# A change to a kernel

A Trainium2 kernel in raw Bass. Each change is traced through the code before it is run; then its result is given, and at the end why.

## The inputs

From the reference program:

~~~python
D_MODEL = 1024
BATCH = 1
SEQ = 512
DEPTH = 2
BLOCK_Q = 128
EPS = 1e-6
SB_HEADS = 8
SB_HEAD_DIM = 64
MLA_HEADS = 8
MLA_Q_LORA = 256
MLA_KV_LORA = 128
MLA_NOPE = 64
MLA_ROPE = 32
MLA_V = 64
ROPE_THETA = 10000.0
DSA_HEADS = 8
DSA_HEAD_DIM = 64
IDX_HEADS = 8
IDX_DIM = 32
TOPK_MAX = 256
REL_BUCKETS = 32
REL_MAX_DIST = 128
N_BRANCH = 3
BRANCH_WIDTH = 512
IN_SIZES = (SB_HEADS * SB_HEAD_DIM, SB_HEADS * SB_HEAD_DIM, SB_HEADS * SB_HEAD_DIM,
            MLA_Q_LORA, MLA_KV_LORA, MLA_ROPE,
            DSA_HEADS * DSA_HEAD_DIM, DSA_HEAD_DIM, DSA_HEAD_DIM,
            IDX_HEADS * IDX_DIM, IDX_DIM, IDX_HEADS,
            BRANCH_WIDTH, BRANCH_WIDTH, BRANCH_WIDTH,
            N_BRANCH * D_MODEL)
D_IN = sum(IN_SIZES)
kernel_name = 'hybrid_sb_mla_dsa_gated_block'
_gather_rows = jax.vmap(lambda a, i: a[i])
_drawn_inputs = setup_inputs
def setup_inputs(seed: int = 0) -> dict:
    key = jax.random.key(seed)
    ks = jax.random.split(key, 17)
    f32 = jnp.float32
    def nrm(k, shape, scale):
        return jax.random.normal(k, shape, f32) * scale
    def gain(k, shape):
        return 1.0 + 0.02 * jax.random.normal(k, shape, f32)
    x = jax.random.normal(ks[0], (BATCH, SEQ, D_MODEL), f32)
    offset = jax.random.randint(ks[1], (BATCH, 1), 0, 1024, dtype=jnp.int32)
    positions = offset + jnp.arange(SEQ, dtype=jnp.int32)[None, :]
    return {
        'x': x,
        'positions': positions,
        'norm_g': gain(ks[2], (DEPTH, D_MODEL)),
        'w_in': nrm(ks[3], (DEPTH, D_MODEL, D_IN), D_MODEL ** -0.5),
        'mla_q_norm_g': gain(ks[4], (DEPTH, MLA_Q_LORA)),
        'mla_kv_norm_g': gain(ks[5], (DEPTH, MLA_KV_LORA)),
        'mla_w_uq': nrm(ks[6], (DEPTH, MLA_Q_LORA, MLA_HEADS * (MLA_NOPE + MLA_ROPE)), MLA_Q_LORA ** -0.5),
        'mla_w_ukv': nrm(ks[7], (DEPTH, MLA_KV_LORA, MLA_HEADS * (MLA_NOPE + MLA_V)), MLA_KV_LORA ** -0.5),
        'mla_q_g': gain(ks[8], (DEPTH, MLA_NOPE + MLA_ROPE)),
        'mla_k_g': gain(ks[9], (DEPTH, MLA_NOPE + MLA_ROPE)),
        'dsa_q_g': gain(ks[10], (DEPTH, DSA_HEAD_DIM)),
        'dsa_k_g': gain(ks[11], (DEPTH, DSA_HEAD_DIM)),
        'rel_bias': nrm(ks[12], (REL_BUCKETS, DSA_HEADS), 0.5),
        'gate_b': nrm(ks[13], (DEPTH, N_BRANCH, D_MODEL), 0.02),
        'w_branch': nrm(ks[14], (DEPTH, N_BRANCH, BRANCH_WIDTH, D_MODEL), BRANCH_WIDTH ** -0.5),
        'w_out': nrm(ks[15], (DEPTH, D_MODEL, D_MODEL), D_MODEL ** -0.5),
    }
def setup_inputs(seed=0):
    import zlib
    import numpy as np
    out = dict(_drawn_inputs(seed))
    spreads = {}
    factors = {'norm_g': 3.956,
     'mla_q_norm_g': 8.0,
     'mla_kv_norm_g': 8.0,
     'mla_q_g': 8.0,
     'mla_k_g': 8.0,
     'dsa_q_g': 8.0,
     'dsa_k_g': 8.0,
     'gate_b': 8.0}
    for name, (base, spread) in spreads.items():
        noise = np.random.default_rng([zlib.crc32(name.encode()), seed]).standard_normal(out[name].shape)
        drawn = base * np.exp(spread * noise) if base else spread * noise
        out[name] = __import__('jax').numpy.asarray(drawn.astype(out[name].dtype))
    for name, factor in factors.items():
        out[name] = (out[name] * factor).astype(out[name].dtype)
    return out
~~~

## The kernel

This version passes the check below. Parts that the changes do not touch are left out, as marked.

~~~python
from contextlib import ExitStack
import math
import numpy as np
import concourse.bass as bass
from concourse import mybir
ALU = mybir.AluOpType
ACT = mybir.ActivationFunctionType
F32 = mybir.dt.float32
F32R = mybir.dt.float32r
BF16 = mybir.dt.bfloat16
I32 = mybir.dt.int32
AX_X = mybir.AxisListType.X
P = 128
D = 1024
S = 512
DEPTH = 2
KT = D // P
ST = S // P
HEADS = 8
# ... lines 20 to 27 left out
EPS = 1e-6
# ... lines 29 to 37 left out
SLAB = 264
# ... lines 39 to 42 left out
OFF = [P * (t * (t + 1) // 2) for t in range(ST)]
SOFF = [P * (t * ST - t * (t - 1) // 2) for t in range(ST)]
STRIPS = P * ST * (ST + 1) // 2
# ... lines 46 to 52 left out
def constants():
    r = np.arange(P)
    eye = np.eye(P)
# ... lines 56 to 73 left out
def slab_plan():
    plan = ["small", "ix_q", "sa_q0", "sa_q1", "sa_k0", "sa_k1", "sa_v0", "sa_v1",
            "ckv_dsk", "ds_q0", "ds_q1", "c_q", "uq", "ukv"]
# ... lines 77 to 82 left out
SLABS = slab_plan()
NS = len(SLABS)
SLAB_NO = {n: i for i, n in enumerate(SLABS)}
RAW, RING = 2, 2
N_SOFT = 2 * HEADS * ST
S_RING, T_RING = 2, 2
T_LAG, AV_LAG = 3, 5
# ... lines 90 to 95 stand in the diff
        self.sem, self.name, self.known = sem, name, known
        self.n, self.events = 0, {}
    def tick(self, *event, by=1):
        self.n += by
        self.events[event] = self.n
        return self.sem, by
    def at(self, *event):
        return self.sem, self.known[self.name][event] if self.name in self.known else 1
def build(nc, x, positions, norm_g, w_in, q_norm_g, kv_norm_g, w_uq, w_ukv, mla_q_g, mla_k_g,
          dsa_q_g, dsa_k_g, rel_bias, gate_b, w_branch, w_out, consts, out, bias_dram, known):
    signals = {}
    ctx = ExitStack()
    with ctx:
        def signal(name):
            signals[name] = Signal(ctx.enter_context(nc.semaphore(name)), name, known)
            return signals[name]
        arena_bytes = 207 * 1024
        arena_base = (nc.sbuf_base + 63) // 64 * 64
        ctx.enter_context(nc.sbuf_tensor("arena", [P, arena_bytes // 4], F32))
        base = arena_base
        cursor = [base]
        def place(name, shape, dt, at=None):
            size = int(np.prod(shape[1:])) * (2 if dt == BF16 else 4)
            size = (size + 31) // 32 * 32
            if at is None:
                at = cursor[0]
                cursor[0] += size
                assert cursor[0] <= base + arena_bytes, (name, cursor[0] - base)
            return nc.alloc_sbuf_tensor_at(name, shape, dt, offset=at), at + size
# ... lines 125 to 127 left out
        eye, suffix, all_later, ones, per_head, first_qk, big_eye_f, causal_f = (
# ... lines 129 to 136 left out
        gains = sb("gains", [P, DEPTH, N_GAINS + 3 * KT])
        stat = sb("stat", [P, 64])
        x_sb = sb("x_sb", [P, ST, D])
        h_hi = sb("h_hi", [P, KT, S], F32R)
        h_lo = sb("h_lo", [P, KT, S], F32R)
        raw = sb("raw", [P, RAW, KT * SLAB])
        w_hi = sb("w_hi", [P, RING, KT * SLAB], F32R)
# ... lines 144 to 151 stand in the diff
        ds_v = sb("ds_v", [P, ST, HD])
        ix_w = sb("ix_w", [P, ST, HEADS])
        score = sb("score", [P, STRIPS])
# ... lines 155 to 158 left out
        sa_v_at = cursor[0]
        sa_v = sb("sa_v", [P, ST, BW])
        q_head, at = place("q_head", [P, 2, S], F32, sa_q_at)
        k_head, at = place("k_head", [P, 2, S], F32, at)
        q_sq, at = place("q_sq", [P, S], F32, at)
        q_rs, at = place("q_rs", [P, S], F32, at)
        k_rs, at = place("k_rs", [P, S], F32, at)
        v_b = place("v_b", [P, ST, BW], F32, sa_v_at)[0]
        y_dsa = place("y_dsa", [P, 4, S], F32, sa_v_at)[0]
# ... lines 168 to 172 left out
        bias = place("bias", [P, 2, STRIPS], F32, lora_at)[0]
# ... lines 174 to 178 left out
        soft, at = place("soft", [P, 3, S], F32, tmp_at)
        sp, at = place("sp", [P, 2, STRIPS], F32, at)
        gain_row = place("gain_row", [P, D], F32, at)[0]
        stick_a, end = place("stick_a", [P, 2, S], F32, at)
        probs, at = place("probs", [P, PR, S], F32, tmp_at)
        probs_t, at = place("probs_t", [P, PTR, S], F32, at)
        ix_q, at = place("ix_q_sb", [P, 2, S], F32, tmp_at)
        ix_k, at = place("ix_k_sb", [P, S], F32, at)
        ix_relu, at = place("ix_relu", [P, 3, S], F32, at)
        cursor[0] = end
        assert cursor[0] <= base + arena_bytes, cursor[0] - base
        br_hi, at = place("br_hi", [P, 4, S], F32R, u_at)
        br_lo, at = place("br_lo", [P, 4, S], F32R, at)
        merged, at = place("merged", [P, KT, S], F32, at)
        assert at <= sa_v_at, (at, sa_v_at)
        gate, at = place("gate", [P, 4, S], F32, sa_v_at + 4 * S * 4)
# ... lines 195 to 200 stand in the diff
        edge = place("edge", [P, P], F32, u_at + 4096)[0]
        step = place("step", [P, 4, P // 4], F32, u_at + 8192)[0]
        step_f = place("step_w", [P, 32], F32, u_at + 10240)[0]
        prev_f = place("prev_w", [P, 32], F32, u_at + 11264)[0]
        reach = place("reach", [P, 8, S], F32, y_at)[0]
        bias_out = place("bias_out", [P, 2, S], F32, u_at + 12288)[0]
        ang = place("ang", [P, S], F32, u_at + 16384)[0]
        turns = place("turns", [P, S], F32, u_at + 18432)[0]
        bank = [ctx.enter_context(nc.psum_tensor(f"bank{i}", [P, S], F32)) for i in range(8)]
# ... lines 210 to 212 left out
        x_in = signal("x_in")
        setup_dve = signal("setup_dve")
        cos_done = signal("cos_done")
        reach_ready = signal("reach_ready")
        bias_mm = signal("bias_mm")
# ... lines 218 to 231 stand in the diff
        dense = signal("dense")
        act_evac = signal("act_evac")
        dve_evac = signal("dve_evac")
# ... lines 235 to 262 left out
        up_gated = signal("up_gated")
        merge = signal("merge")
        merged_hi = signal("merged_hi")
# ... lines 266 to 277 stand in the diff
        dense_tiles = (["ix_k", "k_pe"] + [f"nat{s}" for s in range(ST)] + ["ix_q0", "ix_q1"]
                       + [f"sa_q{j}" for j in range(4)] + [f"sa_k{j}" for j in range(4)]
                       + ["c_kv", "ds_k"] + [f"ds_q{j}" for j in range(4)] + ["c_q0", "c_q1"]
# ... lines 281 to 297 left out
        def hslab(name, kt, a, b, hi=True, width=2 * P):
            t = w_hi if hi else w_lo
            return t[:, SLAB_NO[name] % RING, kt * width + a:kt * width + b]
        def br_split(e, l, n, m):
# ... lines 302 to 305 left out
            e.copy(br_hi[:, m, :], yt).then_inc(*merged_hi.tick("br", n, m))
# ... lines 307 to 310 left out
        def _(sp_eng):
            e = sp_eng
            e.dma_start(mats[:], consts).then_inc(*consts_in.tick("mats", by=16))
            e.dma_start(pos_i[:], positions[0:1, :].to_broadcast([P, S])).then_inc(*pos_in.tick("pos", by=16))
            e.wait_ge(*setup_dve.at("steps_zero"))
            for qq in range(4):
                e.dma_start(step_f[32 * qq:32 * qq + 32, 8 * qq:8 * qq + 8], rel_bias).then_inc(*pos_in.tick("rb", qq, by=16))
                e.dma_start(prev_f[32 * qq + 1:32 * qq + 32, 8 * qq:8 * qq + 8],
                            rel_bias[0:BUCKETS - 1, :]).then_inc(*pos_in.tick("rbp", qq, by=16))
            for s in range(ST):
                e.dma_start(x_sb[:, s, :], x[0, s * P:(s + 1) * P, :]).then_inc(*x_in.tick("x", s, by=16))
            for G in range(S // 16):
                w = P * (G // 8 + 1)
                e.wait_ge(*bias_evac.at(G))
                e.dma_start(bias_dram[:, 16 * G:16 * G + 16, 0:w].rearrange("h q k -> q h k"),
                            bias_out[:, G % 2, 0:w]).then_inc(*bias_stored[G % 2].tick(G, by=16))
            def pieces(name, l):
                slot = raw[:, SLAB_NO[name] % RAW, :]
                wl = w_in[l].rearrange("(c p) n -> p c n", p=P)
                def cols(view, a, col, n):
                    return view[:, :, a:a + n], wl[:, :, col:col + n]
                v8 = slot[:, 0:KT * SLAB].rearrange("p (c n) -> p c n", c=KT)
                v256 = slot[:, 0:KT * 2 * P].rearrange("p (c n) -> p c n", c=KT)
                v512 = slot[:, 0:4 * S].rearrange("p (c n) -> p c n", c=4)
                if name == "small":
                    return ([cols(v8, 32 * i, COL["ix_k"], 32) for i in range(4)]
                            + [cols(v8, 128, COL["ds_v"], HD), cols(v8, 192, COL["k_pe"], 32),
                               cols(v8, 224, COL["k_pe"] + 16, 16), cols(v8, 240, COL["k_pe"], 16),
                               cols(v8, 256, COL["ix_w"], HEADS)])
                if name == "ckv_dsk":
                    return [cols(v256, 0, COL["c_kv"], P), cols(v256, P, COL["ds_k"], HD),
                            cols(v256, P + HD, COL["ds_k"], HD)]
                if name == "uq":
                    v = slot[:, 0:2 * 8 * P].rearrange("p (c h n) -> p c h n", c=2, h=HEADS)
                    src = w_uq[l].rearrange("(c p) (h n) -> p c h n", p=P, h=HEADS)
                    return [r for c in range(2) for r in (
                        (v[:, c, :, 0:QK], src[:, c, :, :]),
                        (v[:, c, :, QK:QK + 16], src[:, c, :, NOPE + 16:QK]),
                        (v[:, c, :, QK + 16:P], src[:, c, :, NOPE:NOPE + 16]))]
                if name == "ukv":
                    return [(slot[:, 0:HEADS * P], w_ukv[l])]
                if name.startswith("sa_v"):
                    j = int(name[-1])
                    return [(v512, wl[:, 4 * j:4 * j + 4, COL["sa_v"]:COL["sa_v"] + BW])]
                if name.startswith("up"):
                    n, half = int(name[2]), int(name[4])
                    return [(v512, w_branch[l, n].rearrange("(c p) n -> p c n", p=P)[:, :, half * S:(half + 1) * S])]
                if name.startswith("out"):
                    c, j = int(name[3]), int(name[5])
                    return [(v512, w_out[l].rearrange("(c p) n -> p c n", p=P)[:, 4 * j:4 * j + 4, c * S:(c + 1) * S])]
                if name[0] in "zg":
                    n, j = int(name[1]), int(name[3])
                    col = COL[name[0]] + n * (BW if name[0] == "z" else D) + 2 * P * j
                elif name in ("ix_q", "c_q"):
                    col = COL[name]
# ... lines 366 to 385 stand in the diff
                for h in range(HEADS):
                    if h >= 2:
                        e.wait_ge(*row_max.at(N_SOFT // 2 + 4 * (h - 2) + ST - 1))
                    else:
                        e.wait_ge(*dense.at(f"kh{HEADS - 1}"))
                    for t in range(ST):
                        e.dma_start(bias[:, h % 2, OFF[t]:OFF[t] + P * (t + 1)],
                                    bias_dram[h, t * P:(t + 1) * P, 0:P * (t + 1)]
# ... lines 394 to 400 stand in the diff
                e.dma_start(out[0, s * P:(s + 1) * P, :], x_sb[:, s, :]).then_inc(stored.sem, 16)
            e.wait_ge(stored.sem, 16 * ST)
        def slab_size(name):
            if name == "small":
                return KT * SLAB
            if name == "ukv":
                return HEADS * P
            return KT * 2 * P
        def last_use(name):
            if name == "small":
# ... lines 411 to 419 left out
            if name == "ukv":
# ... lines 421 to 423 left out
            if name.startswith("out"):
                return out_mm, (int(name[3]), int(name[5]), ST - 1)
# ... lines 426 to 430 left out
        def wait_ring_slot(e, name):
            s = SLAB_NO[name]
            if s >= RING:
                sig, event = last_use(SLABS[s - RING])
                e.wait_ge(*sig.at(*event))
# ... lines 436 to 442 stand in the diff
        def split_lo(e, name, part=None):
            s, n = SLAB_NO[name], slab_size(name)
            a, b = (0, n) if part is None else (part * n // 2, (part + 1) * n // 2)
            e.wait_ge(*hi_ready.at(name, part or 0))
            e.tensor_tensor(w_lo[:, s % RING, a:b], raw[:, s % RAW, a:b],
                            w_hi[:, s % RING, a:b].bitcast(F32), ALU.subtract).then_inc(*lo_signal(name).tick(name))
# ... lines 449 to 456 left out
        def _(pe):
            pe.wait_ge(*consts_in.at("mats"))
            for G in range(S // 16):
# ... lines 460 to 462 left out
                for g4 in range(4):
# ... lines 464 to 467 left out
                    mm.then_inc(*bias_mm.tick(g))
            meet(pe, 1)
            with pe.Fori(0, DEPTH) as l:
                def use(name):
                    pe.wait_ge(*lo_signal(name).at(name))
# ... lines 473 to 486 left out
                    b = tile_bank(tile)
                    return three(b[0:m, :], [(hslab(name, k, a, a + m, True, width), hslab(name, k, a, a + m, False, width),
                                              h_hi[:, k, :], h_lo[:, k, :]) for k in range(KT)])
# ... lines 490 to 505 stand in the diff
                    b = tile_bank(f"nat{s}")
                    q = slice(s * P, (s + 1) * P)
                    mm = three(b[:, 0:136], [(h_hi[:, k, q], h_lo[:, k, q], hslab("small", k, P, SLAB, True, SLAB),
                                              hslab("small", k, P, SLAB, False, SLAB)) for k in range(KT)])
                    mm.then_inc(*dense.tick(f"nat{s}"))
                use("ix_q")
# ... lines 512 to 521 left out
                for part in ("sa_q", "sa_k"):
                    for j in range(4):
                        if j % 2 == 0:
                            use(f"{part}{j // 2}")
                        project(f"{part}{j}", f"{part}{j // 2}", (j % 2) * P, P).then_inc(*dense.tick(f"{part}{j}"))
# ... lines 527 to 586 left out
                        pe.wait_ge(*act_evac.at(tile + "sq"))
# ... lines 588 to 610 left out
                ukv = [w[:, SLAB_NO["ukv"] % RING, 0:HEADS * P].rearrange("p (h n) -> p h n", h=HEADS) for w in (w_hi, w_lo)]
# ... lines 612 to 727 left out
                pe.wait_ge(*merge.at("lo", KT - 1))
                for c in range(2):
                    for j in range(2):
                        use(f"out{c}_{j}")
                        for s in range(ST):
                            if j == 0 and c == 1:
                                pe.wait_ge(*x_new.at(0, s))
                            elif j == 0 and s < 2:
# ... lines 736 to 738 left out
                            three(bank[2 + s][:, :],
                                  [(m_hi[:, 4 * j + k, q], m_lo[:, 4 * j + k, q], hslab(name, k, 0, S, True, S),
                                    hslab(name, k, 0, S, False, S)) for k in range(4)],
                                  start=j == 0, stop=j == 1).then_inc(*out_mm.tick(c, j, s))
# ... lines 743 to 748 stand in the diff
                                ).then_inc(*gains_in.tick(i, rows.start, by=16))
                column(0, slice(0, P), kv_norm_g)
                column(1, slice(0, P), q_norm_g[:, 0:P])
# ... lines 752 to 759 left out
                for ll in range(DEPTH):
                    for n in range(3):
                        e.dma_start(gains[:, ll, N_GAINS + 8 * n:N_GAINS + 8 + 8 * n],
                                    gate_b[ll, n].rearrange("(m p) -> p m", p=P)
                                    ).then_inc(*gains_in.tick("b", ll, n, by=16))
            e.wait_ge(*setup_dve.at("angle"))
            e.activation(ang[64:P, :], turns[64:P, :], ACT.Sin).then_inc(*cos_done.tick("sin"))
            for G in range(S // 16):
                w = P * (G // 8 + 1)
                e.wait_ge(*bias_mm.at(4 * G + 3))
                if G >= 2:
# ... lines 771 to 794 stand in the diff
                units = [(h, t) for h in range(HEADS) for t in range(1, ST)]
                for u, (h, t) in enumerate(units):
                    w = P * (t + 1)
# ... lines 798 to 800 left out
                    e.activation(ix_relu[:, u % 3, 0:w], bank[2 + u % 4][:, 0:w], ACT.Relu, scale=IDX_DIM ** -0.5
                                 ).then_inc(*ix_relu_done.tick(u))
                hi(3)
                nxt = 4
                for part, dst in (("sa_q", sa_q), ("sa_k", sa_k)):
                    for j in range(4):
                        e.wait_ge(*dense.at(f"{part}{j}"))
                        e.copy(dst[:, j, :], dbank(f"{part}{j}")[:, :]).then_inc(*act_evac.tick(f"{part}{j}"))
                        if j % 2:
                            hi(nxt)
                            nxt += 1
                hi(8)
                for s in range(ST):
                    e.wait_ge(*dense.at("sa_v", 1, s))
                    e.copy(sa_v[:, s, :], bank[2 + s][:, :]).then_inc(*act_evac.tick("sa_v", s))
                hi(9)
                def rs_of(tile, n, dst, scale=1.0):
                    e.wait_ge(*norm_sum.at(tile))
                    e.activation(dst, bank[NORM][:, :], ACT.Ln, bias=stat[:, 60:61], scale=1.0 / n
                                 ).then_inc(*act_evac.tick(tile + "ln"))
                    e.wait_ge(*act_evac.at(tile + "ln"))
                    b = 0.0 if scale == 1.0 else stat[:, 61:62] if scale == HD ** -0.5 else stat[:, 62:63]
                    e.activation(dst, dst, ACT.Exp, scale=-0.5, bias=b).then_inc(*act_evac.tick(tile + "rs"))
                units = [(h, kt) for h in range(HEADS) for kt in reversed(range(ST))]
                fill = ["c_kv", "ds_k", "ds_q0", "ds_q1", "ds_q2", "ds_q3", "c_q0", "c_q1"]
                for i in range(len(units) + 5):
                    if i < len(units):
# ... lines 828 to 830 left out
                        e.activation(v, v, ACT.Exp).then_inc(*stick_exp.tick("exp", i))
                        e.wait_ge(*stick_exp.at("exp", i))
                        e.activation(v, v, ACT.Ln, bias=1.0).then_inc(*stick_exp.tick("ln", i))
                    k = i // 4
                    if i % 4 == 1 and k < len(fill):
# ... lines 836 to 839 left out
                        e.activation(norm_sq[:, :], dbank(tile)[:, :], ACT.Square).then_inc(*act_evac.tick(tile + "sq"))
# ... lines 841 to 851 left out
                    if i == 4:
                        e.wait_ge(*dve_evac.at("c_kv"))
                        e.copy(ckv_hi[:, :], norm_out[:, :]).then_inc(*act_evac.tick("ckv_hi"))
                    if i == 33:
                        for c in range(2):
                            e.wait_ge(*dve_evac.at(f"c_q{c}"))
                            e.copy(cq_hi[:, c, :], cq_out[c][:, :]).then_inc(*act_evac.tick(f"cq_hi{c}"))
# ... lines 859 to 866 left out
                for s in range(ST):
# ... lines 868 to 870 left out
                    e.copy(v_b[:, s, :], dbank(f"v_b{s}")[:, :]).then_inc(*act_evac.tick(f"v_b{s}"))
                def sq_q(h):
                    e.wait_ge(*dense.at(f"qh{h}"))
                    e.activation(q_sq[:, :], dbank(f"qh{h}")[:, :], ACT.Square).then_inc(*act_evac.tick(f"qh{h}sq"))
# ... lines 875 to 888 left out
                def exp_of(u):
# ... lines 890 to 894 left out
                    dst = probs[:, u % PR, 0:w]
                    e.activation(dst, s_bank(u)[:, 0:w] if br == "mla" else dst, ACT.Exp, bias=stat[:, 16 + u % 4:17 + u % 4],
                                 accum_out=stat[:, 20 + u % 4:21 + u % 4]).then_inc(*probs_exp.tick(u))
# ... lines 898 to 902 left out
                for i in range(N_SOFT + AV_LAG + 1):
                    u = i - AV_LAG - 1
                    if 0 <= u and u % 8 == 7:
                        e.wait_ge(*pv_done.at("soft", u))
                        pair = u // 8
                        dst = y[:, 4 + pair, :] if pair < 4 else y_dsa[:, pair - 4, :]
                        e.copy(dst, bank[Y][:, :]).then_inc(*y_out["mla" if pair < 4 else "dsa"].tick(pair % 4))
# ... lines 910 to 921 left out
                    if 0 <= u < N_SOFT and soft_units[u][0] == "dsa":
# ... lines 923 to 925 left out
                        e.copy(probs_t[:, u % PTR, 0:w], t_bank(u)[:, 0:w]).then_inc(*probs_t_ready["dsa"].tick(u))
# ... lines 927 to 932 left out
                for n in range(3):
# ... lines 934 to 945 left out
                    for half in range(2):
                        for m in range(4):
# ... lines 948 to 952 left out
                            e.activation(gate[:, m, :], dbank(f"g{n}_{mm}")[:, :], ACT.Sigmoid,
                                         bias=gain[:, N_GAINS + g:N_GAINS + 1 + g]).then_inc(*gate_sig.tick(f"g{n}_{mm}"))
                            if m % 2:
                                hi(nxt)
                                nxt += 1
                        if n == 2:
                            for m in range(4 * half, 4 * half + 4):
                                e.wait_ge(*merge.at("sum", 16 + m))
                                e.copy(m_hi[:, m, :], merged[:, m, :]).then_inc(*merged_hi.tick(m))
# ... lines 962 to 971 stand in the diff
            e.memset(step_f[:, :], 0.0).then_inc(*setup_dve.tick("z0"))
            e.memset(prev_f[:, :], 0.0).then_inc(*setup_dve.tick("steps_zero"))
            e.memset(stat[:, 60:61], EPS).then_inc(*setup_dve.tick("c0"))
            e.memset(stat[:, 61:62], math.log(HD ** -0.5)).then_inc(*setup_dve.tick("c1"))
            e.memset(stat[:, 62:63], math.log(QK ** -0.5)).then_inc(*setup_dve.tick("c2"))
            e.wait_ge(*consts_in.at("mats"))
            e.tensor_copy(big_eye[:, :], big_eye_f).then_inc(*setup_dve.tick("be"))
            e.tensor_copy(causal[:, :], causal_f).then_inc(*setup_dve.tick("ca"))
            e.wait_ge(*pos_in.at("rbp", 3))
            e.tensor_copy(pos_f[:, :], pos_i[:, :]).then_inc(*setup_dve.tick("pos"))
            e.tensor_tensor(step_f[:, :], step_f[:, :], prev_f[:, :], ALU.subtract).then_inc(*setup_dve.tick("steps"))
            e.wait_ge(*setup_dve.at("steps"))
            for qq in range(4):
                r = slice(32 * qq, 32 * qq + 32)
                e.tensor_scalar(edge[r, :], pos_f[r, qq:S:4], thr[r, :], None, ALU.subtract).then_inc(*setup_dve.tick("edge", qq))
            hi_rows = slice(64, P)
            e.tensor_scalar(ang[hi_rows, :], pos_f[hi_rows, :], inv_freq[hi_rows, :], None, ALU.mult).then_inc(*setup_dve.tick("a0"))
            e.wait_ge(*setup_dve.at("a0"))
# ... lines 990 to 993 left out
            e.tensor_scalar(stat[hi_rows, 58:59], phase[hi_rows, :], 1.0 / tau, None, ALU.mult).then_inc(*setup_dve.tick("ph"))
            e.wait_ge(*setup_dve.at("ph"))
            magic = 1.5 * 2.0 ** 23
            e.tensor_scalar(turns[hi_rows, :], ang[hi_rows, :], 1.0 / tau, stat[hi_rows, 58:59], ALU.mult, ALU.add).then_inc(*setup_dve.tick("t0"))
            e.wait_ge(*setup_dve.at("t0"))
            e.tensor_scalar(turns[hi_rows, :], turns[hi_rows, :], magic, None, ALU.add).then_inc(*setup_dve.tick("t1"))
            e.wait_ge(*setup_dve.at("t1"))
            e.tensor_scalar(turns[hi_rows, :], turns[hi_rows, :], magic, None, ALU.subtract).then_inc(*setup_dve.tick("t2"))
            e.wait_ge(*setup_dve.at("t2"))
            for i, c in enumerate((c1, c2, c3)):
                e.scalar_tensor_tensor(ang[hi_rows, :], turns[hi_rows, :], -c, ang[hi_rows, :], ALU.mult, ALU.add
                                       ).then_inc(*setup_dve.tick("r", i))
                e.wait_ge(*setup_dve.at("r", i))
            e.tensor_scalar(ang[hi_rows, :], ang[hi_rows, :], phase[hi_rows, :], 3.1415925, ALU.add, ALU.min).then_inc(*setup_dve.tick("r3"))
            e.wait_ge(*setup_dve.at("r3"))
            e.tensor_scalar(turns[hi_rows, :], ang[hi_rows, :], -3.1415925, None, ALU.max).then_inc(*setup_dve.tick("angle"))
            e.wait_ge(*cos_done.at("sin"))
            e.tensor_scalar(cos_sin[hi_rows, :], ang[hi_rows, :], sign[hi_rows, :], None, ALU.mult).then_inc(*setup_dve.tick("cs"))
            for g in range(S // 4):
                w = P * (g // 32 + 1)
                if g >= 8:
                    e.wait_ge(*bias_mm.at(g - 8))
                e.tensor_scalar(reach[:, g % 8, 0:w], pos_f[:, 0:w], edge[:, g:g + 1], None, ALU.is_le
# ... lines 1017 to 1053 stand in the diff
                b = dbank("k_pe")
                e.scalar_tensor_tensor(k_rope[64:96, :], b[64:96, :], gain[64:96, 4:5], cos_sin[64:96, :],
                                       ALU.mult, ALU.mult).then_inc(*dve_evac.tick("kr0"))
                e.scalar_tensor_tensor(norm_out[64:96, :], b[96:P, :], gain[96:P, 4:5], cos_sin[96:P, :],
                                       ALU.mult, ALU.mult).then_inc(*dve_evac.tick("k_pe"))
                e.wait_ge(*dve_evac.at("k_pe"))
                e.tensor_tensor(k_rope[96:P, :], k_rope[64:96, :], norm_out[64:96, :], ALU.add).then_inc(*dve_evac.tick("kr1"))
                e.tensor_tensor(k_rope[64:96, :], k_rope[64:96, :], norm_out[64:96, :], ALU.add).then_inc(*dve_evac.tick("kr"))
                for s in range(ST):
# ... lines 1063 to 1065 left out
                    e.tensor_scalar(ix_w[:, s, :], b[:, P:P + HEADS], HEADS ** -0.5, None, ALU.mult
# ... lines 1067 to 1071 left out
                for u, (h, t) in enumerate(units):
                    w = P * (t + 1)
                    dst, src, wt = score[:, OFF[t]:OFF[t] + w], ix_relu[:, u % 3, 0:w], ix_w[:, t, h:h + 1]
                    e.wait_ge(*ix_relu_done.at(u))
                    if h == 0:
                        e.tensor_scalar(dst, src, wt, None, ALU.mult).then_inc(*score_sum.tick(u))
                    else:
                        e.wait_ge(*score_sum.at(u - 3))
                        e.scalar_tensor_tensor(dst, src, wt, dst, ALU.mult, ALU.add).then_inc(*score_sum.tick(u))
                for rnd in range(TOPK // 8):
                    for t in range(1, ST):
                        row, best = score[:, OFF[t]:OFF[t] + P * (t + 1)], stat[:, 32 + 8 * (t - 1):40 + 8 * (t - 1)]
# ... lines 1084 to 1087 left out
                        e.max(best, row).then_inc(*topk.tick("max", rnd, t))
                    for t in range(1, ST):
                        row, best = score[:, OFF[t]:OFF[t] + P * (t + 1)], stat[:, 32 + 8 * (t - 1):40 + 8 * (t - 1)]
                        e.wait_ge(*topk.at("max", rnd, t))
                        e.match_replace(row, best, row, TAKEN).then_inc(*topk.tick("replace", rnd, t))
# ... lines 1093 to 1104 left out
                for i in range(len(units) + 5):
# ... lines 1106 to 1116 left out
                    if 0 <= i - 1 < len(units):
# ... lines 1118 to 1120 left out
                        e.wait_ge(*stick_exp.at("ln", u))
                        if h >= 2:
                            e.wait_ge(*stick_sum.at(4 * (h - 2) + 3))
                        e.scalar_tensor_tensor(sp[:, h % 2, SOFF[kt]:SOFF[kt] + w], bank[2 + u % 4][:, 0:w], STICK_SCALE,
                                               soft[:, u % 3, 0:w], ALU.mult, ALU.max).then_inc(*stick_sp.tick(u))
                    k = i // 4
                    if i % 4 == 3 and k < len(fill) and fill[k] != "c_q0":
                        tile = fill[k]
                        e.wait_ge(*act_evac.at(tile + "rs"))
# ... lines 1130 to 1149 left out
                def head_k(h):
# ... lines 1151 to 1153 left out
                    e.scalar_tensor_tensor(k_head[0:NOPE, h % 2, :], dbank(f"kh{h}")[0:NOPE, :], gain[0:NOPE, 4:5],
                                           k_rs[0:NOPE, :], ALU.mult, ALU.mult).then_inc(*dve_evac.tick(f"kh{h}"))
                def inverse(u):
# ... lines 1157 to 1159 left out
                    e.reciprocal(stat[:, 24 + u % 4:25 + u % 4], stat[:, 20 + u % 4:21 + u % 4]).then_inc(*row_inv.tick(u))
                head_q(0)
                head_k(0)
                for i in range(N_SOFT + T_LAG):
                    if i < N_SOFT:
# ... lines 1165 to 1173 left out
                        else:
# ... lines 1175 to 1178 left out
                            e.tensor_tensor_reduce(out=probs[:, i % PR, 0:w], in0=s_bank(i)[:, 0:w],
                                                   in1=bias[:, h % 2, OFF[t]:OFF[t] + w], scale=1.0, scalar=TAKEN,
                                                   op0=ALU.add, op1=ALU.max, accum_out=top).then_inc(*row_max.tick("max", i))
                            e.wait_ge(*row_max.at("max", i))
                            e.tensor_scalar(negated, top, -1.0, None, ALU.mult).then_inc(*row_max.tick(i))
# ... lines 1184 to 1198 left out
                for n in range(3):
                    for m in range(4):
# ... lines 1201 to 1204 left out
                        e.tensor_tensor(zs, zs, dbank(tile)[:, :], ALU.mult).then_inc(*branch.tick(tile + "z"))
# ... lines 1206 to 1210 left out
                        e.tensor_tensor(yt, yt, zs, ALU.mult).then_inc(*branch.tick(tile + "y"))
                        e.wait_ge(*merged_hi.at("br", n, m))
                        e.tensor_tensor(br_lo[:, m, :], yt, br_hi[:, m, :].bitcast(F32), ALU.subtract
                                        ).then_inc(*branch.tick(tile + "lo"))
                    for half in range(2):
                        for m in range(4 * half, 4 * half + 4):
# ... lines 1217 to 1219 left out
                            if n == 0:
                                e.tensor_tensor(merged[:, m, :], gate[:, m % 4, :], b[:, :], ALU.mult).then_inc(*merge.tick("sum", ups))
                            else:
                                g = gate[:, m % 4, :]
                                e.tensor_tensor(g, g, b[:, :], ALU.mult).then_inc(*up_gated.tick(ups))
                                e.wait_ge(*up_gated.at(ups))
                                e.tensor_tensor(merged[:, m, :], merged[:, m, :], g, ALU.add).then_inc(*merge.tick("sum", ups))
                            ups += 1
                        if n == 2:
                            for m in range(4 * half, 4 * half + 4):
                                e.wait_ge(*merged_hi.at(m))
                                e.tensor_tensor(m_lo[:, m, :], merged[:, m, :], m_hi[:, m, :].bitcast(F32), ALU.subtract
                                                ).then_inc(*merge.tick("lo", m))
                for c in range(2):
                    for s in range(ST):
# ... lines 1235 to 1248 stand in the diff
                for t in range(1, ST):
                    e.wait_ge(*score_sum.at(n_ix - 4 + t))
                    d = score[:, OFF[t] + P * t:OFF[t] + P * (t + 1)]
                    e.affine_select(out=d, in_=d, pattern=[[-1, P]], compare_op=ALU.is_ge, fill=MASKED, base=0,
                                    channel_multiplier=1).then_inc(*score_masked.tick(t))
                for s in range(3, 10):
                    lo(s)
                units = [(h, kt) for h in range(HEADS) for kt in reversed(range(ST))]
                for i in range(len(units) + 4):
# ... lines 1258 to 1274 left out
                    if i == 34:
                        for c in range(2):
                            e.wait_ge(*act_evac.at(f"cq_hi{c}"))
                            e.tensor_tensor(cq_lo[:, c, :], cq_out[c][:, :], cq_hi[:, c, :].bitcast(F32), ALU.subtract
                                            ).then_inc(*pool_work.tick(f"c_q{c}lo"))
                def rope_k(h):
                    e.wait_ge(*act_evac.at(f"kh{h}rs"))
# ... lines 1282 to 1288 left out
                for i in range(N_SOFT + 1):
                    if i:
# ... lines 1291 to 1293 left out
                        e.tensor_scalar(probs[:, u % PR, 0:w], probs[:, u % PR, 0:w], stat[:, 24 + u % 4:25 + u % 4], 1.0,
                                        ALU.mult, ALU.mult).then_inc(*probs_normed.tick(u))
# ... lines 1296 to 1300 left out
                            e.wait_ge(*pool_work.at(f"kh{h + 1}rope"))
                    if i == SPLIT_Z:
                        lo(SLAB_NO["z0_0"])
# ... lines 1304 to 1309 stand in the diff
        "mla_q_g", "mla_k_g", "dsa_q_g", "dsa_k_g", "rel_bias", "gate_b", "w_branch", "w_out"]
def program(nc, arrays, known):
    args = [nc.dram_tensor(n, a.shape, mybir.dt.from_np(a.dtype), kind="ExternalInput").ap() for n, a in arrays.items()]
    out = nc.dram_tensor("out_dram", (1, S, D), F32, kind="ExternalOutput").ap()
# ... lines 1314 to 1325 left out
~~~

## The check

Each version is built for the chip and then run in the instruction-level simulator with its race detector on. The run must end, and the outputs must be finite and agree with the reference within bounds. A version can fail by a data race, a semaphore race, a deadlock, NaN or inf, wrong values, a read of memory that it has not written, or a refusal by the build. The simulator fills memory that was never written with NaN and refuses most reads of bytes that still belong to an earlier tile.

## Change 1, to the kernel above

~~~diff
--- before.py
+++ after.py
@@ -90,6 +90,7 @@
 DVE_SLABS = SLABS[10:14]
 PR, PTR = 4, 4
 SPLIT_Z = N_SOFT // 2 + 4
+FIRST_LOADS = 10
 N_GAINS = 7
 class Signal:
     def __init__(self, sem, name, known):
@@ -144,8 +145,6 @@
         w_lo = sb("w_lo", [P, RING, KT * SLAB], F32R)
         y_at = cursor[0]
         y = sb("y", [P, 8, S])
-        xn = place("xn", [P, 2, D], F32, y_at)[0]
-        x_sq = place("x_sq", [P, D], F32, y_at + 8192)[0]
         u_at = cursor[0]
         ds_q = sb("ds_q", [P, 4, S])
         ds_k = sb("ds_k", [P, S])
@@ -195,6 +194,8 @@
         z_sig, at = place("z_sig", [P, 2, S], F32, at)
         m_lo, at = place("m_lo", [P, KT, S], F32R, at)
         assert at <= base + arena_bytes, at - base
+        xn = place("xn", [P, ST, D], F32, u_at)[0]
+        x_sq = place("x_sq", [P, D], F32, sa_v_at + 4 * S * 4)[0]
         m_hi = place("m_hi", [P, KT, S], F32R, y_at)[0]
         pos_i = place("pos_i", [P, S], I32, u_at)[0]
         pos_f = place("pos_f", [P, S], F32, u_at + 2048)[0]
@@ -218,14 +219,14 @@
         bias_evac = signal("bias_evac")
         bias_stored = [signal(f"bias_stored{i}") for i in range(2)]
         gains_in = signal("gains_in")
-        gain_row_in = signal("gain_row_in")
+        setup_stored = signal("setup_stored")
         raw_in = [signal(f"raw_in{i}") for i in range(RAW)]
         raw_used = signal("raw_used")
         dve_split = signal("dve_split")
         hi_ready = signal("hi_ready")
+        setup_stat = signal("setup_stat")
         x_stat = signal("x_stat")
         dve_stat = signal("dve_stat")
-        xn_ready = signal("xn_ready")
         x_turned = signal("x_turned")
         h_hi_done = signal("h_hi_done")
         h_lo_done = signal("h_lo_done")
@@ -266,12 +267,14 @@
         out_mm = signal("out_mm")
         x_new = signal("x_new")
         stored = signal("stored")
+        first_in = [ctx.enter_context(nc.semaphore(f"first_in{i}")) for i in range(2)]
         arrived = ctx.enter_context(nc.semaphore("arrived"))
         cleared = ctx.enter_context(nc.semaphore("cleared"))
+        numbers = sorted(s.sem.num for s in signals.values())
+        assert numbers == list(range(numbers[0], numbers[-1] + 1))
         def clear_signals(e):
             e.sem_clear(arrived)
-            for s in signals.values():
-                e.sem_clear(s.sem)
+            e.sem_clear(range(numbers[0], numbers[-1] + 1))
         def meet(e, n):
             e.drain().then_inc(arrived, 1)
             e.wait_ge(cleared, n)
@@ -366,20 +369,37 @@
                 else:
                     col = COL[name[:-1]] + 2 * P * int(name[-1])
                 return [cols(v256, 0, col, 2 * P)]
+            def load_first(l):
+                n = 1
+                e.dma_start(gain_row[:], norm_g[bass.ds(l, 1), :].to_broadcast([P, D])).then_inc(first_in[0], 16)
+                for name in SLABS[:RAW]:
+                    for dst, src in pieces(name, l):
+                        if name == SLABS[0]:
+                            n += 1
+                        e.dma_start(dst, src).then_inc(first_in[SLAB_NO[name]], 16)
+                return n
+            def first_loaded(e):
+                e.wait_ge(first_in[1], 16 * len(pieces(SLABS[1], 0)))
+                e.sem_clear(first_in[1])
+                e.sem_clear(first_in[0])
+            load_first(0)
             for i in range(2):
                 e.wait_ge(*bias_stored[i].at(S // 16 - 2 + i))
+            e.sem_inc(*setup_stored.tick("all"))
             e.wait_ge(arrived, 4)
+            first_loaded(e)
             clear_signals(e)
             e.sem_inc(cleared, 1)
             with e.Fori(0, DEPTH) as l:
                 def load(name):
-                    if SLAB_NO[name] >= RAW:
+                    if SLAB_NO[name] >= 2 * RAW:
                         last = SLABS[SLAB_NO[name] - RAW]
                         e.wait_ge(*lo_signal(last).at(last))
+                    elif name == SLABS[RAW + 1]:
+                        e.wait_ge(*raw_used.at(SLABS[1]))
                     for dst, src in pieces(name, l):
                         e.dma_start(dst, src).then_inc(*raw_in[SLAB_NO[name] % RAW].tick(name, by=16))
-                e.dma_start(gain_row[:], norm_g[bass.ds(l, 1), :].to_broadcast([P, D])).then_inc(*gain_row_in.tick("row", by=16))
-                for name in SLABS[:SLAB_NO["ukv"] + 1]:
+                for name in SLABS[RAW:SLAB_NO["ukv"] + 1]:
                     load(name)
                 load("z0_0")
                 load("z0_1")
@@ -394,7 +414,11 @@
                                     ).then_inc(*bias_in[h % 2].tick(h, by=16))
                 for name in SLABS[SLAB_NO["z0_1"] + 1:]:
                     load(name)
+                for name in SLABS[-RAW:]:
+                    e.wait_ge(*raw_used.at(name))
+                load_first((l + 1) % DEPTH)
                 e.wait_ge(arrived, 4)
+                first_loaded(e)
                 clear_signals(e)
                 e.sem_inc(cleared, 1)
             for s in range(ST):
@@ -436,7 +460,7 @@
         def split_hi(e, name, part=None):
             s, n = SLAB_NO[name], slab_size(name)
             a, b = (0, n) if part is None else (part * n // 2, (part + 1) * n // 2)
-            if not part:
+            if not part and s >= RAW:
                 e.wait_ge(*raw_in[s % RAW].at(name))
                 wait_ring_slot(e, name)
             e.copy(w_hi[:, s % RING, a:b], raw[:, s % RAW, a:b]).then_inc(*hi_ready.tick(name, part or 0))
@@ -490,16 +514,13 @@
                 for s in range(ST):
                     for j in range(2):
                         i = 2 * s + j
-                        if j == 0:
-                            pe.wait_ge(*xn_ready.at(s))
                         if i >= 2:
                             pe.wait_ge(*h_lo_done.at(i - 2))
                         for k in range(4):
                             mm = pe.transpose(bank[i % 2][:, k * P:(k + 1) * P],
-                                              xn[:, s % 2, (4 * j + k) * P:(4 * j + k + 1) * P], eye)
+                                              xn[:, s, (4 * j + k) * P:(4 * j + k + 1) * P], eye)
                         mm.then_inc(*x_turned.tick(i))
                 pe.wait_ge(*h_lo_done.at(7))
-                use("small")
                 project("ix_k", "small", 0, P, SLAB).then_inc(*dense.tick("ix_k"))
                 project("k_pe", "small", P, P, SLAB).then_inc(*dense.tick("k_pe"))
                 for s in range(ST):
@@ -743,6 +764,22 @@
                 meet(pe, l + 2)
         @block.scalar
         def _(e):
+            def next_start(e, setup=False):
+                stats = setup_stat if setup else x_stat
+                for s in range(ST):
+                    e.wait_ge(*(x_in.at("x", ST - 1) if setup else x_new.at(1, s)))
+                    e.activation(x_sq[:, :], x_sb[:, s, :], ACT.Square, accum_out=stat[:, s:s + 1]
+                                 ).then_inc(*stats.tick("sq", s))
+                    e.wait_ge(*stats.at("sq", s))
+                e.activation(stat[:, 4:8], stat[:, 0:4], ACT.Ln, bias=stat[:, 60:61], scale=1.0 / D).then_inc(*stats.tick("ln"))
+                e.wait_ge(*stats.at("ln"))
+                e.activation(stat[:, 8:12], stat[:, 4:8], ACT.Exp, scale=-0.5).then_inc(*stats.tick("rs"))
+            def first_hi(e, setup=False):
+                e.wait_ge(first_in[0], 16 * FIRST_LOADS)
+                if not setup:
+                    e.wait_ge(*out_mm.at(1, 0, ST - 1))
+                n = slab_size(SLABS[0])
+                e.copy(w_hi[:, 0, 0:n], raw[:, 0, 0:n]).then_inc(*(setup_stat if setup else x_stat).tick("first_hi"))
             with nc.allow_non_contiguous_dma(reason="one gain per partition, once"):
                 def column(i, rows, src):
                     e.dma_start(gains[rows, :, i:i + 1], src.rearrange("l (p o) -> p l o", o=1)
@@ -771,24 +808,18 @@
                     e.wait_ge(*bias_stored[G % 2].at(G - 2))
                 e.copy(bias_out[:, G % 2, 0:w], bank[G % 2][:, 0:w]).then_inc(*bias_evac.tick(G))
             e.preload_act_table_set("natural_log_exp_and_others")
+            next_start(e, True)
+            first_hi(e, True)
             meet(e, 1)
             with e.Fori(0, DEPTH) as l:
                 def hi(s, part=None):
                     split_hi(e, SLABS[s], part)
-                hi(0)
-                for s in range(ST):
-                    e.activation(x_sq[:, :], x_sb[:, s, :], ACT.Square, accum_out=stat[:, s:s + 1]
-                                 ).then_inc(*x_stat.tick("sq", s))
-                    e.wait_ge(*x_stat.at("sq", s))
-                e.activation(stat[:, 4:8], stat[:, 0:4], ACT.Ln, bias=stat[:, 60:61], scale=1.0 / D).then_inc(*x_stat.tick("ln"))
-                e.wait_ge(*x_stat.at("ln"))
-                e.activation(stat[:, 8:12], stat[:, 4:8], ACT.Exp, scale=-0.5).then_inc(*x_stat.tick("rs"))
+                hi(1)
                 for i in range(2 * ST):
                     s, j = i // 2, i % 2
                     e.wait_ge(*x_turned.at(i))
                     e.copy(h_hi[:, 4 * j:4 * j + 4, s * P:(s + 1) * P],
                            bank[i % 2][:, :].rearrange("p (k q) -> p k q", k=4)).then_inc(*h_hi_done.tick(i))
-                hi(1)
                 e.wait_ge(*dense.at("k_pe"))
                 e.activation(k_sq[64:96, :], dbank("k_pe")[64:96, :], ACT.Square).then_inc(*act_evac.tick("k_pe"))
                 hi(2)
@@ -962,10 +993,12 @@
                         if nxt < NS:
                             hi(nxt)
                             nxt += 1
+                e.preload_act_table_set("natural_log_exp_and_others")
                 while nxt < NS:
                     hi(nxt)
                     nxt += 1
-                e.preload_act_table_set("natural_log_exp_and_others")
+                first_hi(e)
+                next_start(e)
                 meet(e, l + 2)
         @block.vector
         def _(e):
@@ -1017,37 +1050,36 @@
                                 ).then_inc(*reach_ready.tick(g))
             e.wait_ge(*gains_in.at("b", DEPTH - 1, 2))
             e.wait_ge(*x_in.at("x", ST - 1))
+            def next_start(e, stats, mine):
+                v, t, r0, r = (stat[:, i:i + 4] for i in (24, 28, 8, 12))
+                e.wait_ge(*stats.at("rs"))
+                e.tensor_scalar(v, stat[:, 0:4], 1.0 / D, EPS, ALU.mult, ALU.add).then_inc(*mine.tick("rms v"))
+                e.tensor_tensor(t, r0, r0, ALU.mult).then_inc(*mine.tick("rms t0"))
+                e.wait_ge(*mine.at("rms t0"))
+                e.tensor_tensor(t, t, v, ALU.mult).then_inc(*mine.tick("rms t1"))
+                e.wait_ge(*mine.at("rms t1"))
+                e.tensor_scalar(t, t, -0.5, 1.5, ALU.mult, ALU.add).then_inc(*mine.tick("rms t2"))
+                e.wait_ge(*mine.at("rms t2"))
+                e.tensor_tensor(r, r0, t, ALU.mult).then_inc(*mine.tick("rms r"))
+                e.wait_ge(*mine.at("rms r"))
+                e.wait_ge(first_in[0], 16 * FIRST_LOADS)
+                for s in range(ST):
+                    e.scalar_tensor_tensor(xn[:, s, :], x_sb[:, s, :], r[:, s:s + 1], gain_row[:, :],
+                                           ALU.mult, ALU.mult)
+            e.wait_ge(*bias_mm.at(S // 4 - 1))
+            e.wait_ge(*setup_stored.at("all"))
+            next_start(e, setup_stat, setup_dve)
             meet(e, 1)
             with e.Fori(0, DEPTH) as l:
-                v, t, r0, r = (stat[:, i:i + 4] for i in (24, 28, 8, 12))
-                e.wait_ge(*x_stat.at("rs"))
                 e.tensor_copy(gain[:, :], gains[:, l, :]).then_inc(*dve_stat.tick("gain"))
-                e.tensor_scalar(v, stat[:, 0:4], 1.0 / D, EPS, ALU.mult, ALU.add).then_inc(*dve_stat.tick("v"))
-                e.tensor_tensor(t, r0, r0, ALU.mult).then_inc(*dve_stat.tick("t0"))
-                e.wait_ge(*dve_stat.at("t0"))
-                e.tensor_tensor(t, t, v, ALU.mult).then_inc(*dve_stat.tick("t1"))
-                e.wait_ge(*dve_stat.at("t1"))
-                e.tensor_scalar(t, t, -0.5, 1.5, ALU.mult, ALU.add).then_inc(*dve_stat.tick("t2"))
-                e.wait_ge(*dve_stat.at("t2"))
-                e.tensor_tensor(r, r0, t, ALU.mult).then_inc(*dve_stat.tick("r"))
-                e.wait_ge(*dve_stat.at("r"))
-                e.wait_ge(*gain_row_in.at("row"))
                 def h_lo_of(i):
                     s, j = i // 2, i % 2
                     e.wait_ge(*h_hi_done.at(i))
                     cols = (slice(None), slice(4 * j, 4 * j + 4), slice(s * P, (s + 1) * P))
                     e.tensor_tensor(h_lo[cols], bank[i % 2][:, :].rearrange("p (k q) -> p k q", k=4),
                                     h_hi[cols].bitcast(F32), ALU.subtract).then_inc(*h_lo_done.tick(i))
-                for s in range(ST):
-                    if s >= 2:
-                        e.wait_ge(*x_turned.at(2 * (s - 2) + 1))
-                    e.scalar_tensor_tensor(xn[:, s % 2, :], x_sb[:, s, :], r[:, s:s + 1], gain_row[:, :],
-                                           ALU.mult, ALU.mult).then_inc(*xn_ready.tick(s))
-                    if s:
-                        h_lo_of(2 * s - 2)
-                        h_lo_of(2 * s - 1)
-                h_lo_of(2 * ST - 2)
-                h_lo_of(2 * ST - 1)
+                for i in range(2 * ST):
+                    h_lo_of(i)
                 e.wait_ge(*dense.at("ix_k"))
                 e.tensor_copy(ix_k[:, :], dbank("ix_k")[:, :]).then_inc(*dve_evac.tick("ix_k"))
                 e.wait_ge(*act_evac.at("k_pe"))
@@ -1235,14 +1267,19 @@
                         e.wait_ge(*out_mm.at(c, 1, s))
                         xs = x_sb[:, s, c * S:(c + 1) * S]
                         e.tensor_tensor(xs, xs, bank[2 + s][:, :], ALU.add).then_inc(*x_new.tick(c, s))
+                next_start(e, x_stat, dve_stat)
                 meet(e, l + 2)
         @block.gpsimd
         def _(e):
+            def first_lo(e, stats):
+                n = slab_size(SLABS[0])
+                e.wait_ge(*stats.at("first_hi"))
+                e.tensor_tensor(w_lo[:, 0, 0:n], raw[:, 0, 0:n], w_hi[:, 0, 0:n].bitcast(F32), ALU.subtract)
+            first_lo(e, setup_stat)
             meet(e, 1)
             with e.Fori(0, DEPTH) as l:
                 def lo(s):
                     split_lo(e, SLABS[s])
-                lo(0)
                 lo(1)
                 lo(2)
                 n_ix = 3 * HEADS
@@ -1304,6 +1341,7 @@
                         lo(SLAB_NO["z0_1"])
                 for s in range(SLAB_NO["z0_1"] + 1, NS):
                     lo(s)
+                first_lo(e, x_stat)
                 meet(e, l + 2)
     return {n: s.events for n, s in signals.items()}
 _INS = ["x", "positions", "norm_g", "w_in", "mla_q_norm_g", "mla_kv_norm_g", "mla_w_uq", "mla_w_ukv",
~~~

### Trace

1. Hunks in order.
 - `FIRST_LOADS = 10` is added.
 - `xn` grows to `[P, ST, D]` and moves from `y_at` to `u_at`. `x_sq` moves to `sa_v_at + 8192`.
 - Signals: `gain_row_in` and `xn_ready` go; `setup_stored` and `setup_stat` come. Two plain semaphores `first_in` come, and the clear becomes one range.
 - SP: `load_first` and `first_loaded` are added, `load` gets new conditions, and slabs 0 and 1 load a layer ahead.
 - `split_hi` skips its waits for s < 2.
 - PE: the `xn_ready` wait and `use("small")` go.
 - ACT: `next_start` and `first_hi` run in setup and at layer end. `hi(0)` goes, `hi(1)` moves up, and the table preload moves.
 - DVE: `next_start` runs in setup and at layer end; the `h_lo_of` loop is flattened.
 - Pool: `first_lo` replaces `lo(0)`.

2. Does the constant match the loads? `load_first` issues `gain_row` plus `pieces("small")`: four `ix_k` copies, `ds_v`, three `k_pe` pieces and `ix_w`, nine in all. That makes 10 on `first_in[0]`, and the wait is for 160. The Trainium skill's DMA page warns that a partial count on a shared semaphore proves nothing, but 160 is the whole total. Slab 1 (`ix_q`) is one DMA, 16 on `first_in[1]`. The "small" columns run 0–128, 128–192, 192–224, 224–240, 240–256 and 256–264, so all 264 are written before `first_hi` copies KT*264 elements.

3. Are the `first_in` clears ordered? ACT and DVE wait on `first_in[0]` before their `meet`. SP waits `arrived, 4`, then `first_in[1]`, then clears both. The next `load_first` comes later on SP, a layer further on. Every increment and wait lies before the clear.

4. Does the range clear cover exactly the signals? `first_in`, `arrived` and `cleared` are allocated after all signals, and the assert demands that the numbers be contiguous. The range excludes `first_in` and `cleared`; `arrived` is cleared separately. Whether `sem_clear` takes a range is builder behaviour not printed here.

5. `xn` in setup covers bytes 0..16384 of u: `pos_i`, `pos_f`, `edge` (4096), `step` (8192), `step_f`, `prev_f` and `bias_out` (12288..16384). `ang` begins at 16384, outside. Can a matmul or a store still be reading? DVE waits `bias_mm.at(S // 4 - 1)`, event 127, the last matmul group. It also waits `setup_stored.at("all")`, which SP raises after `bias_stored[0].at(30)` and `bias_stored[1].at(31)`, the last store on each semaphore. `pos_f` and `edge` are read by DVE itself, and `bias_mm` 127 needs the last `reach`. The region is free.

6. `xn` at layer end overlays `br_hi` (0..8192) and `br_lo` (8192..16384); `merged` starts at 16384. Besides DVE's own `br_lo` subtraction, which reads `br_hi`, the readers are the up matmuls. DVE consumed their results to form `merge`, PE waited `merge.at("lo", KT - 1)`, and DVE then waited every `out_mm`. All those readers are finished.
 In the next layer `ds_q` (0..8192), `ds_k` (to 10240), `ds_v`, `ix_w` (to 11392) and `score` (to 16512) lie over `xn`. Can any be written before the eight groups of transposes have read it? `ds_v` and `ix_w` come from nat tiles, which PE issues after `pe.wait_ge(*h_lo_done.at(7))`, itself after `x_turned` 7. `score` follows later still. The overlap closes there.

7. `x_sq` lies on the first 4096 bytes of `gate`. Its layer-end writer waits `x_new.at(1, 0)`, which follows all gate multiplies on DVE through `out_mm`. Each repeated write is separated by `e.wait_ge(*stats.at("sq", s))`. In setup no printed buffer sits there; some placements (lines 168–178) are left out.

8. `gain_row` sits at tmp + 6144 + 10240 = 16384, shared with `stick_a`; `probs` plus `probs_t` end at 16384, so they miss it. The reload follows `raw_used.at` of the last two slabs. Their hi copies waited on ring slots freed by `out0` matmuls, far past the stick phase. The former reader, DVE's `next_start`, precedes the earlier `meet`.

9. Raw and ring slots. The visible plan has 14 names plus z, g, up and out families of 6, 12, 6 and 4 by their index forms: 42 (lines 77–82 left out). Thus `out1_0` falls in slot 0 and `out1_1` in slot 1. `first_hi` writes `w_hi` slot 0 after `out_mm.at(1, 0, ST - 1)`, the last use of `out1_0`. `first_lo` waits `first_hi`, so `w_lo` slot 0 is covered too. Raw slot 0 is reloaded only after `raw_used` for `out1_0`; its lo split waited for its hi copy.
 In the loop, slab 2 loads slot 0 with no wait, but `first_hi` and `first_lo` finished before `meet`'s drain. Slab 3 waits `raw_used.at(SLABS[1])`; slab 4 waits slab 2's lo signal. `hi(1)` reads raw slot 1 after `cleared`, which SP raises after the `first_in[1]` wait.

10. Removed PE waits: the final `xn` writes and `first_lo` carry no increment. Is their completion known? `meet` puts the increment on `e.drain()`; the PSUM page says a drain waits for the engine to go idle. PE passes only after `cleared`. Banks 0 and 1 are free for the same reason, and i >= 2 waits `h_lo_done`.

11. DVE arithmetic. `rms t1` reads t and v: the wait on `rms t0` counts `rms v` before it. The remaining steps wait their predecessors. `r` is waited before its scalar use, as the VectorE page's stale-scalar warning demands. `x_sb` was written by DVE just before, but `rs` from ACT follows `x_new.at(1, s)` for every s.
 Now `gain` loses the intervening `dve_stat` waits. Can `k_rope` read `gain[64:96, 4:5]` stale? Eight `h_lo_of` instructions lie between, and DVE waits `dense.at("ix_k")`, which PE raises after `h_lo_done` 7. DVE is strict FIFO, so `gain` is complete.

12. ACT's `stat[:, 60:61]` is set by memset `c0` before `angle`, which ACT awaited. `x_in.at("x", ST - 1)` is the total of four. Stat columns 24:28, rewritten at layer end, had readers in the softmax, long upstream of `out_mm`. Copy, Square, Ln and Exp follow the preload, and the last Sigmoid precedes it.

13. Could the layer end deadlock? ACT finishes the hi copies, then waits for loads; SP needs Pool's lo splits, which need only those hi copies. ACT then waits `out_mm(1,0,3)`, where PE needs `x_new(0,s)` from DVE, which does not yet wait on ACT. `x_new(1,s)` needs `out1_1` lo, done before `first_lo`. DVE waits `rs` after its `x_new` ticks. No cycle. In setup, SP's stores need PE and ACT evacuations only; `first_lo` waits ACT.

14. The last trip loads layer `(1 + 1) % 2 = 0`, in bounds and unused; stores of `x_sb` follow the barrier. The modulo of a loop value is a builder matter, as is the range clear.

15. Weighing: no memory or semaphore fault follows from printed lines. The riskiest new access is the setup write of `xn` over `bias_out` and `step`, closed by `e.wait_ge(*setup_stored.at("all"))` with the `bias_mm` wait. Residual doubt rests on left-out placements and builder forms. The forecast is that the version will pass.

Verdict before the run: it passes the check (chance of passing: 84 in 100).

### Result

The version passed the check.

## Why change 1 passed

A near version deadlocked:

~~~text
DeadlockException: Deadlock detected!
simulate(): machine quiescent with 53 timeline(s) still parked — deadlock:
  core 0 I-136: parked on SemWait { wait: SyncWait { sync_type: semaphore, id: 107, ant_name: Some("bias_evac"), wait_mode: sem_ge_imm, wait_value: Some(1), wait_reg: None }, receive_overhead_ns: 0 }
  core 0 I-4295: parked on SemWait { wait: SyncWait { sync_type: semaphore, id: 103, ant_name: Some("setup_dve"), wait_mode: sem_ge_imm, wait_value: Some(23), wait_reg: None }, receive_overhead_ns: 8 }
[cut]
~~~

From that version to this one:

~~~diff
--- before.py
+++ after.py
@@ -1054,13 +1054,13 @@
                 v, t, r0, r = (stat[:, i:i + 4] for i in (24, 28, 8, 12))
                 e.wait_ge(*stats.at("rs"))
-                e.tensor_scalar(v, stat[:, 0:4], 1.0 / D, EPS, ALU.mult, ALU.add).then_inc(*mine.tick("v"))
-                e.tensor_tensor(t, r0, r0, ALU.mult).then_inc(*mine.tick("t0"))
-                e.wait_ge(*mine.at("t0"))
-                e.tensor_tensor(t, t, v, ALU.mult).then_inc(*mine.tick("t1"))
-                e.wait_ge(*mine.at("t1"))
-                e.tensor_scalar(t, t, -0.5, 1.5, ALU.mult, ALU.add).then_inc(*mine.tick("t2"))
-                e.wait_ge(*mine.at("t2"))
-                e.tensor_tensor(r, r0, t, ALU.mult).then_inc(*mine.tick("r"))
-                e.wait_ge(*mine.at("r"))
+                e.tensor_scalar(v, stat[:, 0:4], 1.0 / D, EPS, ALU.mult, ALU.add).then_inc(*mine.tick("rms v"))
+                e.tensor_tensor(t, r0, r0, ALU.mult).then_inc(*mine.tick("rms t0"))
+                e.wait_ge(*mine.at("rms t0"))
+                e.tensor_tensor(t, t, v, ALU.mult).then_inc(*mine.tick("rms t1"))
+                e.wait_ge(*mine.at("rms t1"))
+                e.tensor_scalar(t, t, -0.5, 1.5, ALU.mult, ALU.add).then_inc(*mine.tick("rms t2"))
+                e.wait_ge(*mine.at("rms t2"))
+                e.tensor_tensor(r, r0, t, ALU.mult).then_inc(*mine.tick("rms r"))
+                e.wait_ge(*mine.at("rms r"))
                 e.wait_ge(first_in[0], 16 * FIRST_LOADS)
                 for s in range(ST):
~~~

The easiest place to break was event naming. `tick` stores `self.events[event] = self.n`, so a second tick under the same name overwrites the first count, and `at` looks the count up by name in `known`. `next_start(e, setup_stat, setup_dve)` makes the setup call tick into `setup_dve`, which already has "t0", "t1" and "t2" in the angle reduction.

The near version reused those three names. The early `e.wait_ge(*setup_dve.at("t0"))` then asked for the count of the later "t0", an increment behind that wait on the same engine, so the Vector stream likely blocked on itself. Its own wait is not in the printed part.

The rule comes from the code. The message fits: counting the printed ticks from "z0", with none in the left-out lines, "t0" is 16 and "angle" 23, while the later "t0" would be 26. Wait value 23 is thus likely ACT at `e.wait_ge(*setup_dve.at("angle"))`. The `bias_evac` wait for 1 is likely SP at `bias_evac.at(G)` for G = 0, behind ACT.

`mine.tick("rms t0")` and its siblings keep the names apart. "v" and "r" did not collide: the older ones are `("r", i)` and "r3". Before the change these ticks went to `dve_stat`, a separate signal.

On a chip. No chip run of this version is shown, and a pass in the simulator leaves that open.

The trace in hindsight. The outcome was right, but the risk that the near run shows was never tested: no step asked whether the new ticks in `setup_dve` reuse a name. Step 11 only counted the order of "rms v" and "rms t0".

Step 13 is false in "SP's stores need PE and ACT evacuations only": ACT first waits `setup_dve.at("angle")`, and `reach` is written by the Vector engine, so the stores also depend on that stream. That is the chain in the near message.

Steps 4 and 14 left the range clear and the modulo open; the result settles that the builder and simulator accept both. Step 9 rested on the left-out slab plan, steps 7 and 12 partly on left-out lines.

To carry over. When a helper is moved so that it ticks into an existing `Signal`, compare each event name with the names already ticked there, since a repeated name makes earlier waits ask for the later count.
